# A change to a kernel

A Trainium2 kernel in Tile. Each change is traced through the code before it is run; then its result is given, and at the end why.

## The inputs

From the reference program:

~~~python
D_MODEL = 1024
BATCH = 1
SEQ = 512
DEPTH = 1
CHUNK = 128
SGU_WIDTH = D_MODEL
SGU_GROUPS = 4
SGU_GROUP_DIM = SGU_WIDTH // SGU_GROUPS
RET_HEADS = 4
RET_QK_DIM = 256
RET_V_DIM = 256
RET_WIDTH = RET_HEADS * RET_V_DIM
D_FF = 2816
ROPE_BASE = 10000.0
NORM_EPS = 1e-6
IN_WIDTHS = (SGU_WIDTH, SGU_WIDTH, RET_HEADS * RET_QK_DIM, RET_HEADS * RET_QK_DIM,
             RET_WIDTH, RET_WIDTH, D_MODEL, D_MODEL)
IN_WIDTH = sum(IN_WIDTHS)
kernel_name = "hybrid_sgu_retention_macaron_block"
_drawn_inputs = setup_inputs
def setup_inputs(seed: int = 0) -> dict:
    key = jax.random.key(seed)
    ks = jax.random.split(key, 24)
    L, D = DEPTH, D_MODEL
    def nrm(k, shape, scale):
        return jax.random.normal(k, shape, jnp.float32) * scale
    base_logit = jnp.log(2.0 ** (5.0 + jnp.arange(RET_HEADS, dtype=jnp.float32)) - 1.0)
    return {
        "x": nrm(ks[0], (BATCH, SEQ, D), 1.0),
        "ffn1_norm": 1.0 + nrm(ks[1], (L, D), 0.02),
        "ffn1_w_gate": nrm(ks[2], (L, D, D_FF), D ** -0.5),
        "ffn1_w_up": nrm(ks[3], (L, D, D_FF), D ** -0.5),
        "ffn1_w_down": nrm(ks[4], (L, D_FF, D), D_FF ** -0.5),
        "mix_norm": 1.0 + nrm(ks[5], (L, D), 0.02),
        "w_in": nrm(ks[6], (L, D, IN_WIDTH), D ** -0.5),
        "b_in": nrm(ks[7], (L, IN_WIDTH), 0.02),
        "sgu_norm_g": 1.0 + nrm(ks[8], (L, SGU_WIDTH), 0.02),
        "sgu_norm_b": nrm(ks[9], (L, SGU_WIDTH), 0.02),
        "sgu_w_s": nrm(ks[10], (L, SGU_GROUPS, CHUNK, CHUNK), CHUNK ** -0.5),
        "sgu_b_s": 1.0 + nrm(ks[11], (L, SGU_GROUPS, CHUNK), 0.1),
        "ret_decay_logit": jnp.broadcast_to(base_logit, (L, 2, RET_HEADS)) + nrm(ks[12], (L, 2, RET_HEADS), 0.05),
        "w_branch_a": nrm(ks[13], (L, SGU_WIDTH, D), SGU_WIDTH ** -0.5),
        "w_branch_b": nrm(ks[14], (L, RET_WIDTH, D), RET_WIDTH ** -0.5),
        "w_out": nrm(ks[15], (L, D, D), D ** -0.5),
        "ffn2_norm": 1.0 + nrm(ks[16], (L, D), 0.02),
        "ffn2_w_gate": nrm(ks[17], (L, D, D_FF), D ** -0.5),
        "ffn2_w_up": nrm(ks[18], (L, D, D_FF), D ** -0.5),
        "ffn2_w_down": nrm(ks[19], (L, D_FF, D), D_FF ** -0.5),
        "final_norm": 1.0 + nrm(ks[20], (D,), 0.02),
    }
def setup_inputs(seed=0):
    import zlib
    import numpy as np
    out = dict(_drawn_inputs(seed))
    spreads = {}
    factors = {'ffn1_norm': 5.317,
     'mix_norm': 3.243,
     'b_in': 3.532,
     'sgu_norm_g': 71.14,
     'sgu_norm_b': 65.517,
     'ffn2_norm': 31.209,
     'final_norm': 25.865,
     'sgu_b_s': 12.9,
     'ret_decay_logit': 4.048}
    for name, (base, spread) in spreads.items():
        noise = np.random.default_rng([zlib.crc32(name.encode()), seed]).standard_normal(out[name].shape)
        drawn = base * np.exp(spread * noise) if base else spread * noise
        out[name] = __import__('jax').numpy.asarray(drawn.astype(out[name].dtype))
    for name, factor in factors.items():
        out[name] = (out[name] * factor).astype(out[name].dtype)
    return out
~~~

## The kernel

This version passes the check below. Parts that the changes do not touch are left out, as marked.

~~~python
from contextlib import ExitStack
import numpy as np
import concourse.bass as bass
import concourse.tile as tile
from concourse import mybir
from concourse._compat import with_exitstack
F32 = mybir.dt.float32
F32R = mybir.dt.float32r
BF16 = mybir.dt.bfloat16
AF = mybir.ActivationFunctionType
ALU = mybir.AluOpType
P = 128
WARM = 9
S = 512
D = 1024
KT = D // P
DFF = 2816
NF = DFF // P
HEADS = 4
NT = S // P
CHUNK = 128
GROUPS = 4
EPS = 1e-6
# ... lines 24 to 35 stand in the diff
    sc = ctx.enter_context(tc.tile_pool(name="sc", bufs=6))
    sm = ctx.enter_context(tc.tile_pool(name="sm", bufs=2))
    const = ctx.enter_context(tc.tile_pool(name="const", bufs=1))
    ps = ctx.enter_context(tc.tile_pool(name="ps", bufs=8, space=bass.MemoryType.PSUM))
    dram = ctx.enter_context(tc.tile_pool(name="dram", bufs=1, space=bass.MemoryType.DRAM))
    def A(name, dt=F32R):
        return act.tile([P, S], dt, tag="act", name=name)
    def T(name):
        return sc.tile([P, S], F32, tag="t", name=name)
    def PS(name):
        return ps.tile([P, S], F32, tag="ps", name=name)
    cols = const.tile([P, C_N], F32, name="cols")
    ones = const.tile([P, P], F32, name="ones")
# ... lines 49 to 51 left out
    ident = const.tile([P, P], F32, name="ident")
# ... lines 53 to 55 left out
    neghalf = const.tile([P, NT], F32, name="neghalf")
    nc.vector.memset(neghalf, -0.5)
    def split(src, name, lo_pool=None):
        hi = A(name + "_hi")
        nc.scalar.copy(hi, src)
        lo = A(name + "_lo") if lo_pool is None else lo_pool.tile([P, S], F32R, tag="lo", name=name + "_lo")
        nc.vector.tensor_tensor(out=lo, in0=src, in1=hi.bitcast(F32), op=ALU.subtract)
        return hi, lo
    def load_w(w, k0, nk, c0, nc_, name):
        raw = wp.tile([P, nk, nc_], F32, tag="raw", name=name + "_raw")
        nc.sync.dma_start(
            out=raw, in_=w[k0 * P:(k0 + nk) * P, c0:c0 + nc_].rearrange("(k p) c -> p k c", p=P))
        hi = wp.tile([P, nk, nc_], F32R, tag="whi", name=name + "_whi")
        nc.scalar.copy(hi, raw)
        lo = wp.tile([P, nk, nc_], F32R, tag="wlo", name=name + "_wlo")
        nc.vector.tensor_tensor(out=lo, in0=raw, in1=hi.bitcast(F32), op=ALU.subtract)
        return hi, lo
    def mm3(o, lhi, llo, rhi, rlo, first, last):
        nc.tensor.matmul(o, lhi, rhi, start=first, stop=False)
        nc.tensor.matmul(o, lhi, rlo, start=False, stop=False)
        nc.tensor.matmul(o, llo, rhi, start=False, stop=last)
    def proj(o, wt, j, acts, first=True, last=True):
        whi, wlo = wt
        n = len(acts)
        for k, (hi, lo) in enumerate(acts):
            mm3(o, whi[:, k, j * P:(j + 1) * P], wlo[:, k, j * P:(j + 1) * P], hi, lo,
                first and k == 0, last and k == n - 1)
    class Norm:
        def __init__(self, name):
            self.name, self.acc = name, None
        def add(self, src):
            sq = T(self.name + "_sq")
            self.ins = [nc.scalar.activation(sq, src, AF.Square).ins]
            if self.acc is not None:
                self.ins.append(nc.vector.tensor_tensor(out=sq, in0=sq, in1=self.acc, op=ALU.add).ins)
            self.acc = sq
        def behind(self):
            stack = ExitStack()
            for ins in self.ins:
                stack.enter_context(tc.issue_after(ins))
            return stack
        def stats(self, n):
            pt = PS(self.name + "_pss")
            pv = pt[:, 0:2 * NT].rearrange("p (j two) -> p j two", two=2)
            for j in range(NT):
                nc.tensor.matmul(pv[:, j, :], self.acc[:, j * P:(j + 1) * P], ones[:, 0:2], start=True, stop=True)
            var = sm.tile([P, NT], F32, tag="var", name=self.name + "_var")
            nc.vector.tensor_scalar(out=var, in0=pv[:, :, 0], scalar1=1.0 / n, scalar2=EPS, op0=ALU.mult, op1=ALU.add)
            tok = sm.tile([P, NT], F32, tag="tok", name=self.name + "_tok")
            nc.gpsimd.tensor_tensor(out=tok, in0=var, in1=neghalf, op=ALU.pow)
            tok_hi = sm.tile([P, NT], F32R, tag="tok_hi", name=self.name + "_tok_hi")
            nc.vector.tensor_copy(tok_hi, tok)
            tok_lo = sm.tile([P, NT], F32, tag="tok_lo", name=self.name + "_tok_lo")
            nc.vector.tensor_tensor(out=tok_lo, in0=tok, in1=tok_hi.bitcast(F32), op=ALU.subtract)
            self.diag = []
            for part, t in (("hi", tok_hi.bitcast(F32)), ("lo", tok_lo)):
                dg = A(self.name + "_diag_" + part)
                nc.vector.tensor_tensor(
                    out=dg.rearrange("p (j i) -> p j i", i=P),
                    in0=ident.unsqueeze(1).broadcast_to([P, NT, P]),
                    in1=t.unsqueeze(2).broadcast_to([P, NT, P]), op=ALU.mult)
                self.diag.append(dg)
            return tok
        def spread(self):
            pb = PS(self.name + "_pbc")
            nc.tensor.matmul(pb, ones_r, self.diag[0], start=True, stop=False)
            nc.tensor.matmul(pb, ones_r, self.diag[1], start=False, stop=True)
            return pb
        def spread_sb(self):
            bc = A(self.name + "_bc", F32)
            nc.scalar.copy(bc, self.spread())
            return bc
    def scaled_split(x, col, name):
        g = cols[:, col:col + 1]
        hi = A(name + "_hi")
        nc.scalar.activation(hi, x, AF.Copy, scale=g)
        lo = A(name + "_lo")
# ... lines 133 to 204 stand in the diff
            if p == 6 and aside is not None:
# ... lines 206 to 247 stand in the diff
    sin = hp.tile([P, S], F32, name="sin")
    bvr = hp.tile([P, D], F32, name="bvr")
    E = [hp.tile([P, EW], F32, name=f"E{hd}") for hd in range(HEADS)]
    def tables():
        with tc.issue_after(started[0]), tc.issue_after(started[1]), tc.issue_after(started[2]):
            nc.sync.dma_start(out=cos, in_=cos_d)
            nc.sync.dma_start(out=sin, in_=sin_d)
            nc.sync.dma_start(out=bvr, in_=rows_d[:, R_BVR:R_BVR + D].partition_broadcast(P))
            dec = hp.tile([P, 8], F32, name="dec")
            nc.sync.dma_start(out=dec, in_=rows_d[:, R_DEC:R_DEC + 8].partition_broadcast(P))
            lg = hp.tile([P, 8], F32, name="lg")
# ... lines 259 to 261 left out
            pl = hp.tile([P, 8], F32, name="lg_p")
# ... lines 263 to 269 left out
            for n in range(17, 1, -2):
                nc.vector.scalar_tensor_tensor(out=pl, in0=pl, scalar=1.0 / n, in1=s2, op0=ALU.add, op1=ALU.mult)
            nc.vector.scalar_tensor_tensor(out=pl, in0=pl, scalar=1.0, in1=s1, op0=ALU.add, op1=ALU.mult)
            nc.vector.tensor_scalar(out=lg, in0=dec, scalar1=0.0, scalar2=None, op0=ALU.min)
            nc.vector.scalar_tensor_tensor(out=lg, in0=pl, scalar=-2.0, in1=lg, op0=ALU.mult, op1=ALU.add)
            dd = wp.tile([P, 2, EW], F32, tag="raw", name="dd")
            dlt, dneg = dd[:, 0, :], dd[:, 1, :]
            nc.gpsimd.iota(dlt, pattern=[[1, EW]], base=-3 * P, channel_multiplier=-1, allow_small_or_imprecise_dtypes=True)
            nc.vector.tensor_scalar(out=dneg, in0=dlt, scalar1=-1.0, scalar2=0.0, op0=ALU.mult, op1=ALU.max)
            nc.vector.tensor_scalar(out=dlt, in0=dlt, scalar1=0.0, scalar2=None, op0=ALU.max)
            for hd in range(HEADS):
                t = E[hd]
# ... lines 282 to 291 stand in the diff
            k = k0 + i
            hi, lo = h2[k][0][:, j * P:(j + 1) * P], h2[k][1][:, j * P:(j + 1) * P]
            mm3(o, hi, lo, whi[:, i, :], wlo[:, i, :], first and i == 0, last and i == nk - 1)
    def tok_block(col, name, between=None):
        pv = [PS(name) for _ in range(NT)]
        for half in range(2):
            wt = load_w(w_in, 4 * half, 4, col, 512, f"{name}{half}")
            for j in range(NT):
                tok_proj(pv[j], wt, 0, 4, j, 4 * half, half == 0, half == 1)
            if half == 0 and between is not None:
# ... lines 302 to 337 stand in the diff
                c1, c2, op = (cos, sin, ALU.subtract) if j == 0 else (sin, cos, ALU.add)
                q1 = T(name + "c")
                nc.vector.scalar_tensor_tensor(out=q1, in0=tt[0], scalar=b1, in1=c1, op0=ALU.add, op1=ALU.mult)
                q2 = T(name + "s")
                nc.vector.scalar_tensor_tensor(out=q2, in0=tt[1], scalar=b2, in1=c2, op0=ALU.add, op1=ALU.mult)
                nc.vector.tensor_tensor(out=q1, in0=q1, in1=q2, op=op)
                res.append(split(q1, name))
            return res
        def scores(hd, q, k):
            pt = []
            for m in range(NT):
                po = PS("psc")
                ms = slice(m * P, (m + 1) * P)
# ... lines 351 to 354 left out
                nc.vector.scalar_tensor_tensor(out=t, in0=po, scalar=1.0 / 16, in1=E[hd][:, o:o + S],
                                               op0=ALU.mult, op1=ALU.mult)
                pt.append(split(t, "pt"))
            return pt
        def gate_r(hd, st=None):
            col = OFF_G + 256 * hd
            wt = load_w(w_in, 0, KT, col, 256, f"g{hd}")
            res = []
            for j in range(2):
                pg = PS("pg")
                proj(pg, wt, j, h2)
# ... lines 366 to 373 stand in the diff
            hv = 256 * (hd % 2)
            nrm = Norm("nr")
            pr = []
            for d in range(2):
                po = PS("pr")
                vs = slice(hv + P * d, hv + P * d + P)
                for m in range(NT):
                    mm3(po, v[m][0][:, vs], v[m][1][:, vs], pt[m][0], pt[m][1], m == 0, m == NT - 1)
                nrm.add(po)
                pr.append(po)
            return nrm, pr, g
        def r_out(st):
            nrm, pr, g = st
            rbc = nrm.spread_sb()
            for d in range(2):
                t = T("rt")
# ... lines 390 to 410 stand in the diff
                v = v_pair(hd // 2)
            pt = scores(hd, q, k)
            if hd > 0:
                st[0].stats(256)
            g = gate_r(hd, st)
        del q, k
    with ExitStack() as sctx:
        gp = sctx.enter_context(tc.tile_pool(name="gp", bufs=1))
        ws = gp.tile([P, GROUPS, CHUNK], F32, name="ws")
        nc.sync.dma_start(out=ws, in_=ws_d)
        rows = {}
        for nm, off, n in (("bv", R_BV, D), ("bs", R_BS, 512)):
            t = gp.tile([P, n], F32, name=nm)
            nc.sync.dma_start(out=t, in_=rows_d[:, off:off + n].partition_broadcast(P))
            rows[nm] = t
        vv = [[None, None] for _ in range(NT)]
        stats = gp.tile([P, NT, 2, nc.vector.BN_STATS_DIM], F32, name="stats")
        for half in range(2):
            pv = tok_block(OFF_V + 512 * half, "pva", (lambda: last_st[0].stats(256)) if half == 1 else None)
            if half == 0:
                last_st = pv_mm(HEADS - 1, v, pt, g)
                del v, pt, g
            else:
# ... lines 434 to 442 stand in the diff
        sg = gp.tile([P, D], F32, name="sg")
        nc.sync.dma_start(out=sg, in_=rows_d[:, R_SG:R_SG + D].partition_broadcast(P))
        sb = gp.tile([P, D], F32, name="sb")
        nc.sync.dma_start(out=sb, in_=rows_d[:, R_SB:R_SB + D].partition_broadcast(P))
        mv = gp.tile([P, NT, 2], F32, name="mv")
        for j in range(NT):
            nc.vector.bn_aggr(out=mv[:, j, :], in_=stats[:, j])
        vr = gp.tile([P, NT], F32, name="vr")
        nc.vector.tensor_scalar(out=vr, in0=mv[:, :, 1], scalar1=EPS, scalar2=None, op0=ALU.add)
        nc.gpsimd.tensor_tensor(out=vr, in0=vr, in1=neghalf, op=ALU.pow)
        def v_norm(half):
            hs = slice(512 * half, 512 * half + 512)
            for j in range(NT):
                t = vv[j][half]
                nc.vector.tensor_scalar(out=t, in0=t, scalar1=mv[:, j, 0:1], scalar2=vr[:, j:j + 1],
                                        op0=ALU.subtract, op1=ALU.mult)
                nc.vector.tensor_tensor(out=t, in0=t, in1=sg[:, hs], op=ALU.mult)
                nc.vector.tensor_tensor(out=t, in0=t, in1=sb[:, hs], op=ALU.add)
        us = {}
        def u_pair(p):
            wt = load_w(w_in, 0, KT, OFF_U + 256 * p, 256, f"u{p}")
            for j in range(2):
                i = 2 * p + j
# ... lines 466 to 473 stand in the diff
                i = 2 * p + j
                g_ = i // 2
                po = PS("psg")
                for n in range(NT):
                    nc.tensor.matmul(po[:, n * CHUNK:(n + 1) * CHUNK],
                                     vv[n][i // 4][:, (i % 4) * P:(i % 4 + 1) * P], ws[:, g_, :],
                                     start=True, stop=True)
                t = T("st")
                nc.vector.tensor_tensor(
                    out=t.rearrange("p (n c) -> p n c", c=CHUNK),
                    in0=po.rearrange("p (n c) -> p n c", c=CHUNK),
# ... lines 485 to 495 left out
        u_pair(3)
        s_pair(2)
        s_pair(3)
    mix = []
    for mp in range(4):
        tga = load_w(w_in, 0, KT, OFF_GA + 256 * mp, 256, f"ga{mp}")
        tgb = load_w(w_in, 0, KT, OFF_GB + 256 * mp, 256, f"gb{mp}")
        gates = []
        for off, wt in ((OFF_GA, tga), (OFF_GB, tgb)):
            for j in range(2):
# ... lines 506 to 513 stand in the diff
        for j in range(2):
            pa = PS("pa")
            proj(pa, ta, j, a)
            nc.vector.tensor_tensor(out=gates[j], in0=pa, in1=gates[j], op=ALU.mult)
        tb = load_w(wb, 0, KT, 256 * mp, 256, f"wb{mp}")
        for j in range(2):
            pb = PS("pb")
            proj(pb, tb, j, r)
            nc.vector.tensor_tensor(out=gates[2 + j], in0=pb, in1=gates[2 + j], op=ALU.mult)
# ... lines 523 to 624 stand in the diff
    ang = (np.arange(S, dtype=np.float32)[:, None] * theta[None, :]).astype(np.float32)
    return np.ascontiguousarray(np.cos(ang).T), np.ascontiguousarray(np.sin(ang).T)
def kernel(x, ffn1_norm, ffn1_w_gate, ffn1_w_up, ffn1_w_down, mix_norm, w_in, b_in,
           sgu_norm_g, sgu_norm_b, sgu_w_s, sgu_b_s, ret_decay_logit,
           w_branch_a, w_branch_b, w_out, ffn2_norm, ffn2_w_gate, ffn2_w_up, ffn2_w_down,
           final_norm):
    import concourse.bacc as bacc
    from concourse.bass_utils import run_bass_kernel_spmd as run
    c = np.ascontiguousarray
    def col(v):
# ... lines 635 to 656 stand in the diff
~~~

## The check

Each version is built for the chip and then run in the instruction-level simulator with its race detector on. The run must end, and the outputs must be finite and agree with the reference within bounds. A version can fail by a data race, a semaphore race, a deadlock, NaN or inf, wrong values, a read of memory that it has not written, or a refusal by the build. The simulator fills memory that was never written with NaN and refuses most reads of bytes that still belong to an earlier tile. Tile gives a tile its slot at its first write; tiles of one tag take their slots in the order in which the code first writes them, while other ready work may be reordered; a deadlock over slots is found when the kernel is built.

## Change 1, to the kernel above

~~~diff
--- before.py
+++ after.py
@@ -24,12 +24,12 @@
 ENGINES = {mybir.EngineType.PE, mybir.EngineType.SP, mybir.EngineType.Activation, mybir.EngineType.DVE, mybir.EngineType.Pool}
 EW = S + 3 * P
 OFF_U, OFF_V, OFF_Q, OFF_K, OFF_VR, OFF_G, OFF_GA, OFF_GB = (i * 1024 for i in range(8))
-C_G1, C_GM, C_G2, C_GF, C_B = 0, 8, 16, 24, 32
-C_N = 96
-R_BV, R_BVR, R_SG, R_SB, R_BS, R_DEC = 0, 1024, 2048, 3072, 4096, 4608
-R_N = 4616
+C_G1, C_GM, C_G2, C_B = 0, 8, 16, 24
+C_N = 88
+R_BV, R_BVR, R_SG, R_SB, R_BS, R_DEC, R_GF = 0, 1024, 2048, 3072, 4096, 4608, 4616
+R_N = 5640
 @with_exitstack
-def block_kernel(ctx, tc, xT, wg1, wu1, wd1, w_in, wa, wb, wo, wg2, wu2, wd2, cols_d, rows_d, ws_d, cos_d, sin_d, out):
+def block_kernel(ctx, tc, xT, xr, wg1, wu1, wd1, w_in, wa, wb, wo, wg2, wu2, wd2, cols_d, rows_d, ws_d, cos_d, sin_d, out):
     nc = tc.nc
     act = ctx.enter_context(tc.tile_pool(name="act", bufs=60))
     wp = ctx.enter_context(tc.tile_pool(name="wp", bufs=2))
@@ -133,72 +133,129 @@
         nc.vector.scalar_tensor_tensor(out=lo, in0=x, scalar=g, in1=hi.bitcast(F32), op0=ALU.mult, op1=ALU.subtract)
         return hi, lo
     started = []
-    def ffn(tag, x, h, norm, wg, wu, wd, on_x, first=None, last=None, last_weights=None, aside=None):
+    GT = NT // 2
+    GS = S // 2
+    class TokNorm:
+        def __init__(self, name, x):
+            self.name, self.x, self.xn = name, x, {}
+            self.ss = sm.tile([P, NT, 2], F32, tag="ss", name=name + "_ss")
+            self.tok = sm.tile([P, NT], F32, tag="tok", name=name + "_tok")
+        def add(self, j, half):
+            junk = T(self.name + "_sq")
+            nc.scalar.activation(junk, self.x[j][half], AF.Square, accum_out=self.ss[:, j, half:half + 1])
+        def stats(self, j0, n):
+            js = slice(j0, j0 + n)
+            var = sm.tile([P, NT], F32, tag="var", name=self.name + "_var")[:, 0:n]
+            nc.vector.tensor_tensor(out=var, in0=self.ss[:, js, 0], in1=self.ss[:, js, 1], op=ALU.add)
+            nc.vector.tensor_scalar(out=var, in0=var, scalar1=1.0 / D, scalar2=EPS, op0=ALU.mult, op1=ALU.add)
+            nc.gpsimd.tensor_tensor(out=self.tok[:, js], in0=var, in1=neghalf[:, 0:n], op=ALU.pow)
+        def scale(self, j0, n):
+            for half in range(2):
+                for j in range(j0, j0 + n):
+                    t = T(self.name + "_xn")
+                    nc.scalar.activation(t, self.x[j][half], AF.Copy, scale=self.tok[:, j:j + 1])
+                    self.xn[j, half] = t
+        def turn(self, g, col, h):
+            gs = slice(g * GS, (g + 1) * GS)
+            for mp in range(KT // 2):
+                pt = PS(self.name + "_pt")
+                for i in range(2):
+                    m = 2 * mp + i
+                    for jj in range(GT):
+                        nc.tensor.transpose(pt[:, (i * GT + jj) * P:(i * GT + jj + 1) * P],
+                                            self.xn[g * GT + jj, m // 4][:, (m % 4) * P:(m % 4 + 1) * P], ident)
+                for i in range(2):
+                    m = 2 * mp + i
+                    if g == 0:
+                        h.append((A(self.name + "_h_hi"), A(self.name + "_h_lo")))
+                    hi, lo = h[m]
+                    src = pt[:, i * GS:(i + 1) * GS]
+                    gm = cols[:, col + m:col + m + 1]
+                    nc.scalar.activation(hi[:, gs], src, AF.Copy, scale=gm)
+                    nc.vector.scalar_tensor_tensor(out=lo[:, gs], in0=src, scalar=gm, in1=hi[:, gs].bitcast(F32),
+                                                   op0=ALU.mult, op1=ALU.subtract)
+    def proj_group(o, wt, j, acts, g):
+        gs = slice(g * GS, (g + 1) * GS)
+        whi, wlo = wt
+        n = len(acts)
+        for k, (hi, lo) in enumerate(acts):
+            mm3(o[:, gs], whi[:, k, j * P:(j + 1) * P], wlo[:, k, j * P:(j + 1) * P], hi[:, gs], lo[:, gs],
+                k == 0, k == n - 1)
+    CHUNKS = [(0, 8), (8, 8), (16, 6)]
+    def ffn(tag, x, h, norm, wg, wu, wd, first, end, aside=None):
         bc = None
         hidden = {}
-        chunks = [(0, 8), (8, 8), (16, 6)]
         def weights(p):
             wgt = load_w(wg, 0, KT, p * 256, 256, f"{tag}g{p}")
-            with norm.behind() if p == 0 else ExitStack():
-                return wgt, load_w(wu, 0, KT, p * 256, 256, f"{tag}u{p}")
+            return wgt, load_w(wu, 0, KT, p * 256, 256, f"{tag}u{p}")
         def gate_up(p, wt):
             nonlocal bc
             pss = []
             for j in range(2):
                 pg = PS(f"{tag}pg")
                 proj(pg, wt[0], j, h)
-                if bc is None and j == 0:
+                if norm is not None and bc is None and j == 0:
                     norm.stats(D)
                 pu = PS(f"{tag}pu")
                 proj(pu, wt[1], j, h)
                 pss.append((pg, pu))
-                if bc is None:
+                if norm is not None and bc is None:
                     bc = norm.spread_sb()
             return pss
         def evacuate(p, pss):
             for j, (pg, pu) in enumerate(pss):
                 tgt = T(f"{tag}tg")
-                nc.vector.tensor_tensor(out=tgt, in0=pg, in1=bc, op=ALU.mult)
-                nc.scalar.activation(tgt, tgt, AF.Silu)
                 tut = T(f"{tag}tu")
-                nc.vector.tensor_tensor(out=tut, in0=pu, in1=bc, op=ALU.mult)
-                nc.vector.tensor_tensor(out=tut, in0=tut, in1=tgt, op=ALU.mult)
+                if norm is None:
+                    nc.scalar.activation(tgt, pg, AF.Silu)
+                    nc.vector.tensor_tensor(out=tut, in0=pu, in1=tgt, op=ALU.mult)
+                else:
+                    nc.vector.tensor_tensor(out=tgt, in0=pg, in1=bc, op=ALU.mult)
+                    nc.scalar.activation(tgt, tgt, AF.Silu)
+                    nc.vector.tensor_tensor(out=tut, in0=pu, in1=bc, op=ALU.mult)
+                    nc.vector.tensor_tensor(out=tut, in0=tut, in1=tgt, op=ALU.mult)
                 hidden[2 * p + j] = split(tut, f"{tag}hid")
         def down(c):
-            f0, nf = chunks[c]
+            f0, nf = CHUNKS[c]
             acts = [hidden.pop(f0 + i) for i in range(nf)]
-            for mp in range(4):
-                wt = load_w(wd, f0, nf, mp * 256, 256, f"{tag}d{c}_{mp}")
-                pd = [PS(f"{tag}pd") for _ in range(2)]
-                for j in range(2):
-                    proj(pd[j], wt, j, acts[:-2], last=False)
-                for j in range(2):
-                    whi, wlo = wt
-                    for i, (hi, lo) in enumerate(acts[-2:]):
-                        k = nf - 2 + i
-                        mm3(pd[j], whi[:, k, j * P:(j + 1) * P], wlo[:, k, j * P:(j + 1) * P], hi, lo, False, i == 1)
-                for j in range(2):
-                    m = 2 * mp + j
-                    nc.vector.scalar_tensor_tensor(out=x[m], in0=pd[j], scalar=0.5, in1=x[m], op0=ALU.mult, op1=ALU.add)
-                    if c == len(chunks) - 1:
-                        on_x(m)
-        p0 = 0
-        if first is not None:
-            with tc.manual_schedule(engines=ENGINES):
-                pss0 = first([(PS(f"{tag}pg"), PS(f"{tag}pu")) for _ in range(2)])
-                wt = weights(1)
-                for k in range(KT):
-                    norm.add(x[k])
-                pss = gate_up(1, wt)
-                for eng in (mybir.EngineType.SP, mybir.EngineType.Activation, mybir.EngineType.DVE):
-                    started.append([i for i in nc.cur_bb.bb.instructions if i.engine == eng][-1])
-            evacuate(0, pss0)
-            evacuate(1, pss)
-            p0 = 2
+            hf = nf // 2
+            for half in range(2):
+                pd = [PS(f"{tag}pd") for _ in range(NT)]
+                for kh in range(2):
+                    whi, wlo = load_w(wd, f0 + hf * kh, hf, 512 * half, 512, f"{tag}d{c}_{half}{kh}")
+                    for j in range(NT):
+                        js = slice(j * P, (j + 1) * P)
+                        for i in range(hf):
+                            hi, lo = acts[hf * kh + i]
+                            mm3(pd[j], hi[:, js], lo[:, js], whi[:, i, :], wlo[:, i, :],
+                                kh == 0 and i == 0, kh == 1 and i == hf - 1)
+                for j in range(NT):
+                    nc.vector.scalar_tensor_tensor(out=x[j][half], in0=pd[j], scalar=0.5, in1=x[j][half],
+                                                   op0=ALU.mult, op1=ALU.add)
+        def last_weights():
+            f0, nf = CHUNKS[2]
+            w = {}
+            for half in range(2):
+                for k0 in range(0, nf, 3):
+                    raw = wp.tile([P, 3, 512], F32, tag="raw", name="last_raw")
+                    nc.sync.dma_start(
+                        out=raw, in_=wd[(f0 + k0) * P:(f0 + k0 + 3) * P, 512 * half:512 * half + 512].rearrange(
+                            "(k p) c -> p k c", p=P))
+                    for i in range(3):
+                        w[half, k0 + i] = split(raw[:, i, :], "last")
+            return w
+        def last_part(w, acts, j, half):
+            js = slice(j * P, (j + 1) * P)
+            po = PS(f"{tag}pl")
+            nf = len(acts)
+            for k in range(nf):
+                mm3(po, acts[k][0][:, js], acts[k][1][:, js], *w[half, k], k == 0, k == nf - 1)
+            nc.vector.scalar_tensor_tensor(out=x[j][half], in0=po, scalar=0.5, in1=x[j][half], op0=ALU.mult, op1=ALU.add)
+        p0 = first(weights, gate_up, evacuate)
         for p in range(p0, NF // 2):
             wt = weights(p)
-            if last is not None and p == NF // 2 - 1:
-                last_w = last_weights(wd, *chunks[2])
+            if p == NF // 2 - 1:
+                last_w = last_weights()
             evacuate(p, gate_up(p, wt))
             if p == 4:
                 down(0)
@@ -206,42 +263,54 @@
                 aside()
             if p == 8:
                 down(1)
-        if last is None:
-            down(2)
-        else:
-            f0, nf = chunks[2]
-            last(last_w, [hidden.pop(f0 + i) for i in range(nf)])
-    x = [A(f"x{k}", F32) for k in range(KT)]
+        del h[:]
+        acts = [hidden.pop(CHUNKS[2][0] + i) for i in range(CHUNKS[2][1])]
+        end(lambda j, half: last_part(last_w, acts, j, half))
+    xf = [A(f"xf{k}", F32) for k in range(KT)]
+    x = None
     h = []
     norm = Norm("n1")
-    def first(pss):
-        warm = T("warm")
-        nc.vector.memset(warm[:, 0:S // 2], 0.0)
-        nc.scalar.activation(neghalf, neghalf, AF.Silu)
-        nc.vector.memset(neghalf, -0.5)
-        pw = PS("warm")
-        for _ in range(WARM):
-            nc.tensor.matmul(pw, warm[:, 0:P // 2].bitcast(BF16), warm[:, 0:S // 2].bitcast(BF16), start=True, stop=True)
-        for k in range(KT):
-            nc.sync.dma_start(out=x[k], in_=xT[k * P:(k + 1) * P, :])
-            if k == 0:
-                nc.sync.dma_start(out=cols, in_=cols_d)
-            raw = A("first_raw", F32)
-            for i, w in enumerate((wg1, wu1)):
-                nc.sync.dma_start(out=raw[:, 256 * i:256 * (i + 1)], in_=w[k * P:(k + 1) * P, 0:256])
-            h.append(scaled_split(x[k], C_G1 + k, "h1"))
-            whi, wlo = split(raw, "first")
-            for j in range(2):
-                for i in range(2):
-                    js = slice(256 * i + j * P, 256 * i + (j + 1) * P)
-                    mm3(pss[j][i], whi[:, js], wlo[:, js], *h[k], k == 0, k == KT - 1)
-        return pss
-    h2, norm2 = [], Norm("n2")
-    x_dram = dram.tile([D, S], F32, name="x_dram")
-    def on_x1(m):
-        h2.append(scaled_split(x[m], C_GM + m, "h2"))
-        norm2.add(x[m])
-        nc.sync.dma_start(out=x_dram[m * P:(m + 1) * P, :], in_=x[m])
+    def load_x(src):
+        t = [[A(f"x{j}{half}", F32) for half in range(2)] for j in range(NT)]
+        for j in range(NT):
+            for half in range(2):
+                nc.sync.dma_start(out=t[j][half], in_=src[j * P:(j + 1) * P, 512 * half:512 * half + 512])
+        return t
+    def first1(weights, gate_up, evacuate):
+        with tc.manual_schedule(engines=ENGINES):
+            pss = [(PS("apg"), PS("apu")) for _ in range(2)]
+            warm = T("warm")
+            nc.vector.memset(warm[:, 0:S // 2], 0.0)
+            nc.scalar.activation(neghalf, neghalf, AF.Silu)
+            nc.vector.memset(neghalf, -0.5)
+            pw = PS("warm")
+            for _ in range(WARM):
+                nc.tensor.matmul(pw, warm[:, 0:P // 2].bitcast(BF16), warm[:, 0:S // 2].bitcast(BF16), start=True, stop=True)
+            for k in range(KT):
+                nc.sync.dma_start(out=xf[k], in_=xT[k * P:(k + 1) * P, :])
+                if k == 0:
+                    nc.sync.dma_start(out=cols, in_=cols_d)
+                raw = A("first_raw", F32)
+                for i, w in enumerate((wg1, wu1)):
+                    nc.sync.dma_start(out=raw[:, 256 * i:256 * (i + 1)], in_=w[k * P:(k + 1) * P, 0:256])
+                h.append(scaled_split(xf[k], C_G1 + k, "h1"))
+                whi, wlo = split(raw, "first")
+                for j in range(2):
+                    for i in range(2):
+                        js = slice(256 * i + j * P, 256 * i + (j + 1) * P)
+                        mm3(pss[j][i], whi[:, js], wlo[:, js], *h[k], k == 0, k == KT - 1)
+            wt = weights(1)
+            for k in range(KT):
+                norm.add(xf[k])
+            ps1 = gate_up(1, wt)
+            for eng in (mybir.EngineType.SP, mybir.EngineType.Activation, mybir.EngineType.DVE):
+                started.append([i for i in nc.cur_bb.bb.instructions if i.engine == eng][-1])
+        del xf[:]
+        evacuate(0, pss)
+        evacuate(1, ps1)
+        return 2
+    h2 = []
+    x_dram = dram.tile([S, D], F32, name="x_dram")
     hctx = ExitStack()
     hp = hctx.enter_context(tc.tile_pool(name="hp", bufs=1))
     cos = hp.tile([P, S], F32, name="cos")
@@ -282,10 +351,52 @@
                 nc.vector.tensor_scalar(out=t, in0=dlt, scalar1=lg[:, hd:hd + 1], scalar2=None, op0=ALU.mult)
                 nc.vector.scalar_tensor_tensor(out=t, in0=dneg, scalar=lg[:, 4 + hd:5 + hd], in1=t, op0=ALU.mult, op1=ALU.add)
                 nc.scalar.activation(t, t, AF.Exp)
-    ffn("a", x, h, norm, wg1, wu1, wd1, on_x1, first, aside=tables)
-    del h, x
+    xd = [None]
+    class X:
+        def __getitem__(self, j):
+            if xd[0] is None:
+                with tc.issue_after(started[0]):
+                    xd[0] = load_x(xr)
+            return xd[0][j]
+    early = {}
     def bias(col):
         return cols[:, C_B + col // P:C_B + col // P + 1]
+    def hand_over(tag, x, col, h, parts, part, keep):
+        n = TokNorm(tag, x)
+        def block(g, half):
+            for j in range(g * GT, (g + 1) * GT):
+                part(j, half)
+                n.add(j, half)
+                if keep is not None:
+                    nc.sync.dma_start(out=keep[j * P:(j + 1) * P, 512 * half:512 * half + 512], in_=x[j][half])
+        with tc.manual_schedule(engines=ENGINES):
+            block(0, 0)
+            block(1, 0)
+            block(0, 1)
+            n.stats(0, GT)
+            n.scale(0, GT)
+            todo = parts()
+            block(1, 1)
+            n.turn(0, col, h)
+            n.stats(GT, GT)
+            n.scale(GT, GT)
+            for wt, po, j in todo:
+                proj_group(po, wt, j, h, 0)
+            n.turn(1, col, h)
+            for wt, po, j in todo:
+                proj_group(po, wt, j, h, 1)
+    def end1(part):
+        def parts():
+            early["q"] = [PS("q") for _ in range(2)]
+            early["k"] = [PS("k") for _ in range(2)]
+            res = []
+            for nm, off in (("q", OFF_Q), ("k", OFF_K)):
+                wt = load_w(w_in, 0, KT, off, 256, nm + "0")
+                res += [(wt, early[nm][j], j) for j in range(2)]
+            return res
+        hand_over("n2", xd[0], C_GM, h2, parts, part, x_dram)
+    ffn("a", X(), h, norm, wg1, wu1, wd1, first1, end1, aside=tables)
+    xd[0] = None
     def tok_proj(o, wt, j0, nk, j, k0, first, last):
         whi, wlo = wt
         for i in range(nk):
@@ -302,36 +413,24 @@
                 between()
         return pv
     a, r = [], []
-    q0 = load_w(w_in, 0, KT, OFF_Q, 256, "q0")
     with hctx:
-        bc = tok = None
         def v_pair(hp_):
             pv = tok_block(OFF_VR + 512 * hp_, "pv")
             out_ = []
             for j in range(NT):
                 t = T("vt")
-                nc.vector.scalar_tensor_tensor(out=t, in0=pv[j], scalar=tok[:, j:j + 1],
-                                               in1=bvr[:, 512 * hp_:512 * hp_ + 512], op0=ALU.mult, op1=ALU.add)
+                nc.vector.tensor_tensor(out=t, in0=pv[j], in1=bvr[:, 512 * hp_:512 * hp_ + 512], op=ALU.add)
                 out_.append(split(t, "v"))
             return out_
-        def rot(off, hd, name, between=None, wt=None):
-            nonlocal bc
+        def rot(off, hd, name):
             col = off + 256 * hd
-            if wt is None:
+            if hd == 0:
+                tt = early.pop(name)
+            else:
                 wt = load_w(w_in, 0, KT, col, 256, f"{name}{hd}")
-            tt = []
-            for j in range(2):
-                pq = PS(name)
-                proj(pq, wt, j, h2)
-                tt.append(pq)
-                if j == 0 and between is not None:
-                    between()
-            if bc is None:
-                bc = norm2.spread_sb()
-            for j in range(2):
-                t = T(name + "t")
-                nc.vector.tensor_tensor(out=t, in0=tt[j], in1=bc, op=ALU.mult)
-                tt[j] = t
+                tt = [PS(name) for _ in range(2)]
+                for j in range(2):
+                    proj(tt[j], wt, j, h2)
             b1, b2 = bias(col), bias(col + P)
             res = []
             for j in range(2):
@@ -366,8 +465,7 @@
                 if j == 0 and st is not None:
                     r_out(st)
                 t = A("g", F32)
-                nc.vector.tensor_tensor(out=t, in0=pg, in1=bc, op=ALU.mult)
-                nc.scalar.activation(t, t, AF.Silu, bias=bias(col + P * j))
+                nc.scalar.activation(t, pg, AF.Silu, bias=bias(col + P * j))
                 res.append(t)
             return res
         def pv_mm(hd, v, pt, g):
@@ -390,21 +488,10 @@
                 nc.vector.tensor_tensor(out=t, in0=pr[d], in1=rbc, op=ALU.mult)
                 nc.vector.tensor_tensor(out=t, in0=t, in1=g[d], op=ALU.mult)
                 r.append(split(t, "r"))
-        def stats2():
-            nonlocal tok
-            tok = norm2.stats(D)
         st = v = None
         for hd in range(HEADS):
-            if hd == 0:
-                q = rot(OFF_Q, hd, "q", stats2, q0)
-            else:
-                q = rot(OFF_Q, hd, "q")
-            if hd == 0:
-                with norm2.behind():
-                    k0 = load_w(w_in, 0, KT, OFF_K, 256, "k0")
-                k = rot(OFF_K, hd, "k", wt=k0)
-            else:
-                k = rot(OFF_K, hd, "k")
+            q = rot(OFF_Q, hd, "q")
+            k = rot(OFF_K, hd, "k")
             if hd > 0:
                 st = pv_mm(hd - 1, v, pt, g)
             if hd % 2 == 0:
@@ -434,9 +521,7 @@
                 r_out(last_st)
             for j in range(NT):
                 t = A("va", F32)
-                nc.vector.scalar_tensor_tensor(out=t, in0=pv[j], scalar=tok[:, j:j + 1],
-                                               in1=rows["bv"][:, 512 * half:512 * half + 512],
-                                               op0=ALU.mult, op1=ALU.add)
+                nc.vector.tensor_tensor(out=t, in0=pv[j], in1=rows["bv"][:, 512 * half:512 * half + 512], op=ALU.add)
                 nc.scalar.activation(t, t, AF.Gelu)
                 nc.vector.bn_stats(out=stats[:, j, half, :], in_=t)
                 vv[j][half] = t
@@ -466,8 +551,7 @@
                 pu = PS("pu")
                 proj(pu, wt, j, h2)
                 t = A("ut", F32)
-                nc.vector.tensor_tensor(out=t, in0=pu, in1=bc, op=ALU.mult)
-                nc.scalar.activation(t, t, AF.Gelu, bias=bias(OFF_U + P * i))
+                nc.scalar.activation(t, pu, AF.Gelu, bias=bias(OFF_U + P * i))
                 us[i] = t
         def s_pair(p):
             for j in range(2):
@@ -506,8 +590,7 @@
                 pg = PS("pgt")
                 proj(pg, wt, j, h2)
                 t = T("gt")
-                nc.vector.tensor_tensor(out=t, in0=pg, in1=bc, op=ALU.mult)
-                nc.scalar.activation(t, t, AF.Sigmoid, bias=bias(off + P * (2 * mp + j)))
+                nc.scalar.activation(t, pg, AF.Sigmoid, bias=bias(off + P * (2 * mp + j)))
                 gates.append(t)
         ta = load_w(wa, 0, KT, 256 * mp, 256, f"wa{mp}")
         pas = []
@@ -523,102 +606,47 @@
             nc.vector.tensor_tensor(out=gates[j], in0=gates[j], in1=gates[2 + j], op=ALU.add)
             mix.append(split(gates[j], "mix"))
     del a, r, h2
-    x = []
-    for k in range(KT):
-        t = A(f"xb{k}", F32)
-        nc.sync.dma_start(out=t, in_=x_dram[k * P:(k + 1) * P, :])
-        x.append(t)
-    h3, norm3 = [], Norm("n3")
-    for mp in range(4):
-        wt = load_w(wo, 0, KT, 256 * mp, 256, f"wo{mp}")
-        for j in range(2):
-            m = 2 * mp + j
-            po = PS("po")
-            proj(po, wt, j, mix)
-            nc.vector.tensor_tensor(out=x[m], in0=po, in1=x[m], op=ALU.add)
-            h3.append(scaled_split(x[m], C_G2 + m, "h3"))
-            norm3.add(x[m])
-    del mix
-    lp = ctx.enter_context(tc.tile_pool(name="lp", bufs=6))
-    def last_weights(wd, f0, nf):
-        w = {}
-        for cp in range(2):
-            for k0 in range(0, nf, 3):
-                raw = wp.tile([P, 3, 512], F32, tag="raw", name="last_raw")
-                nc.sync.dma_start(out=raw, in_=wd[(f0 + k0) * P:(f0 + k0 + 3) * P, 512 * cp:512 * cp + 512].rearrange(
-                    "(k p) c -> p k c", p=P))
-                for i in range(3):
-                    w[cp, k0 + i] = split(raw[:, i, :], "last", lp if cp else None)
-        return w
-    def last(w, acts):
-        nf = len(acts)
-        HS = S // 2
-        nt = NT // 2
-        class Half:
-            def __init__(self, half):
-                self.hs = slice(half * HS, (half + 1) * HS)
-                self.acc = T("n4_acc")[:, 0:HS]
-                self.sqs = [self.acc]
-                self.xg = wp.tile([P, KT, HS], F32, tag="raw", name="n4_xg")
-            def down(self, ms, split_k=True):
-                pd = {m: PS("bpd")[:, 0:HS] for m in ms}
-                for ks in (range(nf - 2), range(nf - 2, nf)) if split_k else (range(nf),):
-                    for m in ms:
-                        cs = slice((m % 4) * P, (m % 4 + 1) * P)
-                        for k in ks:
-                            whi, wlo = w[m // 4, k]
-                            mm3(pd[m], whi[:, cs], wlo[:, cs], acts[k][0][:, self.hs], acts[k][1][:, self.hs],
-                                k == 0, k == nf - 1)
-                for m in ms:
-                    xm = x[m][:, self.hs]
-                    nc.vector.scalar_tensor_tensor(out=xm, in0=pd[m], scalar=0.5, in1=xm, op0=ALU.mult, op1=ALU.add)
-                    if m == 0:
-                        nc.scalar.activation(self.acc, xm, AF.Square)
-                    else:
-                        sq = T("n4_sq")[:, 0:HS]
-                        nc.scalar.activation(sq, xm, AF.Square)
-                        if m < KT - 2:
-                            nc.vector.tensor_tensor(out=self.acc, in0=self.acc, in1=sq, op=ALU.add)
-                        else:
-                            self.sqs.append(sq)
-                    nc.scalar.activation(self.xg[:, m, :], xm, AF.Copy, scale=cols[:, C_GF + m:C_GF + m + 1])
-            def stats(self):
-                pt = PS("n4_pss")
-                pv = pt[:, 0:2 * nt].rearrange("p (j two) -> p j two", two=2)
-                for j in range(nt):
-                    js = slice(j * P, (j + 1) * P)
-                    for i, sq in enumerate(self.sqs):
-                        nc.tensor.matmul(pv[:, j, :], sq[:, js], ones[:, 0:2], start=i == 0, stop=i == 2)
-                var = sm.tile([P, NT], F32, tag="var", name="n4_var")[:, 0:nt]
-                nc.vector.tensor_scalar(out=var, in0=pv[:, :, 0], scalar1=1.0 / D, scalar2=EPS,
-                                        op0=ALU.mult, op1=ALU.add)
-                tok = sm.tile([P, NT], F32, tag="tok", name="n4_tok")[:, 0:nt]
-                nc.gpsimd.tensor_tensor(out=tok, in0=var, in1=neghalf[:, 0:nt], op=ALU.pow)
-                self.diag = T("n4_diag")[:, 0:HS]
-                nc.vector.tensor_tensor(
-                    out=self.diag.rearrange("p (j i) -> p j i", i=P), in0=ident.unsqueeze(1).broadcast_to([P, nt, P]),
-                    in1=tok.unsqueeze(2).broadcast_to([P, nt, P]), op=ALU.mult)
-            def store(self):
-                pb = PS("n4_pbc")[:, 0:HS]
-                nc.tensor.matmul(pb, ones, self.diag, start=True, stop=True)
-                for m in range(0, KT, 2):
-                    y = self.xg[:, m:m + 2, :]
-                    nc.vector.tensor_tensor(out=y, in0=y, in1=pb.unsqueeze(1).broadcast_to([P, 2, HS]), op=ALU.mult)
-                    nc.sync.dma_start(out=out[m * P:(m + 2) * P, self.hs].rearrange("(k p) c -> p k c", p=P), in_=y)
-        with tc.manual_schedule(engines=ENGINES):
-            h0, h1 = Half(0), Half(1)
-            h0.down(range(0, 4))
-            for m in range(4, KT, 2):
-                h0.down(range(m, m + 2))
-            h1.down(range(0, 2))
-            h0.stats()
-            h1.down(range(2, 4))
-            h0.store()
-            h1.down(range(4, 6))
-            h1.down(range(6, 8), False)
-            h1.stats()
-            h1.store()
-    ffn("b", x, h3, norm3, wg2, wu2, wd2, None, last=last, last_weights=last_weights)
+    x = load_x(x_dram)
+    wos = {}
+    h3 = []
+    def wo_part(j, half):
+        js = slice(j * P, (j + 1) * P)
+        po = PS("po")
+        for kh in range(2):
+            if (half, kh) not in wos:
+                wos[half, kh] = load_w(wo, 4 * kh, 4, 512 * half, 512, f"wo{half}{kh}")
+        for k in range(KT):
+            whi, wlo = wos[half, k // 4]
+            mm3(po, mix[k][0][:, js], mix[k][1][:, js], whi[:, k % 4, :], wlo[:, k % 4, :], k == 0, k == KT - 1)
+        nc.vector.tensor_tensor(out=x[j][half], in0=po, in1=x[j][half], op=ALU.add)
+    pss0 = [(PS("bpg"), PS("bpu")) for _ in range(2)]
+    def parts2():
+        res = []
+        for i, w in enumerate((wg2, wu2)):
+            wt = load_w(w, 0, KT, 0, 256, f"b{i}0")
+            res += [(wt, pss0[j][i], j) for j in range(2)]
+        return res
+    hand_over("n3", x, C_G2, h3, parts2, wo_part, None)
+    del mix[:]
+    def first2(weights, gate_up, evacuate):
+        evacuate(0, pss0)
+        return 1
+    def end2(part):
+        n = TokNorm("n4", x)
+        gf = wp.tile([P, D], F32, tag="raw", name="gf")
+        nc.sync.dma_start(out=gf, in_=rows_d[:, R_GF:R_GF + D].partition_broadcast(P))
+        for j in range(NT):
+            for half in range(2):
+                part(j, half)
+                n.add(j, half)
+            n.stats(j, 1)
+            for half in range(2):
+                hs = slice(512 * half, 512 * half + 512)
+                y = T("y")
+                nc.vector.scalar_tensor_tensor(out=y, in0=x[j][half], scalar=n.tok[:, j:j + 1], in1=gf[:, hs],
+                                               op0=ALU.mult, op1=ALU.mult)
+                nc.sync.dma_start(out=out[j * P:(j + 1) * P, hs], in_=y)
+    ffn("b", x, h3, None, wg2, wu2, wd2, first2, end2)
 def _tables():
     d = 256
     theta = (np.float32(10000.0) ** (-np.arange(0, d, 2, dtype=np.float32) / np.float32(d))).astype(np.float32)
@@ -635,22 +663,23 @@
         return np.asarray(v).reshape(-1, P).T
     cos, sin = _tables()
     arrays = {
-        "xT": c(np.asarray(x)[0].T),
+        "xT": c(np.asarray(x)[0].T), "xr": c(np.asarray(x)[0]),
         "wg1": c(ffn1_w_gate[0]), "wu1": c(ffn1_w_up[0]), "wd1": c(ffn1_w_down[0]),
         "w_in": c(w_in[0]), "wa": c(w_branch_a[0]), "wb": c(w_branch_b[0]), "wo": c(w_out[0]),
         "wg2": c(ffn2_w_gate[0]), "wu2": c(ffn2_w_up[0]), "wd2": c(ffn2_w_down[0]),
-        "cols": c(np.concatenate([col(ffn1_norm), col(mix_norm), col(ffn2_norm), col(final_norm), col(b_in)], axis=1)),
+        "cols": c(np.concatenate([col(ffn1_norm), col(mix_norm), col(ffn2_norm), col(b_in)], axis=1)),
         "rows": c(np.concatenate([np.asarray(b_in)[0, OFF_V:OFF_V + D], np.asarray(b_in)[0, OFF_VR:OFF_VR + D],
                                   np.asarray(sgu_norm_g)[0], np.asarray(sgu_norm_b)[0],
-                                  np.asarray(sgu_b_s)[0].reshape(-1), np.asarray(ret_decay_logit)[0].reshape(-1)]))[None],
+                                  np.asarray(sgu_b_s)[0].reshape(-1), np.asarray(ret_decay_logit)[0].reshape(-1),
+                                  np.asarray(final_norm).reshape(-1)]))[None],
         "ws": c(np.asarray(sgu_w_s)[0].transpose(2, 0, 1)),
         "cos": cos, "sin": sin,
     }
     nc = bacc.Bacc("TRN2", target_bir_lowering=False, num_devices=1)
     args = [nc.dram_tensor(f"in_{n}", a.shape, F32, kind="ExternalInput").ap() for n, a in arrays.items()]
-    out = nc.dram_tensor("out_y", (D, S), F32, kind="ExternalOutput").ap()
+    out = nc.dram_tensor("out_y", (S, D), F32, kind="ExternalOutput").ap()
     with tile.TileContext(nc) as tc:
         block_kernel(tc, *args, out)
     res = run(nc, [{f"in_{n}": np.asarray(a) for n, a in arrays.items()}], core_ids=[0])
     y = res.results[0]["out_y"]
-    return c(y.T)[None]
+    return c(y)[None]
~~~

### Trace

1. The diff in order.
   - Header: `C_GF` goes, `C_B` becomes 24, `C_N` 88, `R_GF` 4616, `R_N` 5640; argument `xr` is new.
   - `TokNorm`: `sm` tags `ss`, `tok`, `var`; `sc` tiles `_sq` and `_xn`; PSUM `_pt`; `A` tiles for h.
   - `proj_group`: half-width groups in one bank.
   - `ffn`: x is token-major (4 x 2 tiles of [P,512]), `down` has the hidden tiles stationary, and `last_weights` puts 24 tiles in `act`.
   - `first1`, `load_x`, and `x_dram` as [S,D].
   - `hand_over`, `end1`, `early` PSUM tiles.
   - Mixer: the products with bc and tok go.
   - Tail: `wo_part`, `parts2`, `first2`, `end2`; pool `lp` goes. Host: new arrays, output (S,D).

2. Constants. cols: three norms of 8 plus 8192/128 = 64 make 88, with the bias at 24. rows: 4 x 1024 + 512 + 8 = 4616, then 1024 more to 5640. `arrays` begins xT, xr, wg1, as the signature does. These agree.

3. When does a slot come free? In the passing mixer loop `tga`, `tgb`, `ta`, `tb` are four named weight tiles on two `whi` slots. Release must therefore follow the last accessor, not the Python name, so the dict `wos` does not pin slots.

4. `act`, 60 slots, ffn a. At `down(0)`: h 16, bc 1, x 8, hidden 10 x 2 = 20, total 45. At p=10 `last_weights` comes before the last evacuate: h 16 + x 8 + bc 1 + hidden 16..19 = 8 + w 24 = 57. The four tiles of hidden 20 and 21 would make 61. They are written only after `gate_up(10)`, the last reader of h, whose 16 tiles then come free. gate_up(10) itself writes PSUM only, so no cycle. In ffn b there is no bc, so it is looser.

5. `end1`: x 8, w 24, acts 12 = 44, plus h2 16 = 60 at the very worst. `n.turn(0,...)` follows `block(1, 1)`, the last use of w and acts, so they come free too.

6. Mixer: h2 16 + a 16 + r 16 + mix 12 = 60 at mp=3. The last mix tiles follow the last reads of h2, as before, and bc no longer takes a slot. The later `load_x(x_dram)` waits for those releases.

7. `sc`, 6 slots. `scale(0,GT)` writes 4 `_xn`; block(1,1) adds two junk tiles, total 6. Each junk tile dies at its own activation. `turn(0)` frees the four before `scale(GT,GT)`. Nothing waits in a ring.

8. `wp` in the second hand-over. block(0,0) loads wo00 and wo01; block(0,1) loads wo10 and wo11 after block(1,0) has been issued. Then `todo = parts()` writes two more `whi`/`wlo` pairs, while wo10 and wo11 are still read by `block(1, 1)`, later in the code. Could this lock under `manual_schedule`?
   - PE: block(1,1) matmuls follow block(0,1), and need wo10, wo11, mix and two banks.
   - ACT: scale(0), then the hi copy that waits for the slot.
   - DVE: stats, then the lo subtract that waits, then the evacuations of block(1,1).
   The banks: `pss0` is not written yet, and earlier `po` tiles were evacuated before the subtract. PE therefore finishes block(1,1) without DVE or ACT, and the slots free. With order held per engine no cycle forms. A total order over all engines would lock, but the argument `engines=ENGINES` points to per-engine order; the printed code does not settle it.

9. The same place in `end1`: the parts use `act` tiles, so the `wp` slots are free after p=10. The SP stores to x_dram precede the q and k loads and wait only for x.

10. PSUM. first1: pss 4, pg, pu, then pb, which is freed before the second pair; the maximum is 8, as before. hand_over: 4 `_pt`, then 4 early tiles, then 4 `_pt` that reuse freed banks. 8 banks suffice.

11. Flags in `proj_group`: group 0 ends at k=7 before group 1 starts with start=True. The Trainium skill (PSUM) states that this clears bits and not data, over the whole bank; group 0 is complete, so nothing is lost. The four transposes in one bank do not accumulate.

12. Layout in `turn`: destination (i*2+jj)*128, source slice i*256 of width 256, tokens g*256+jj*128. m=5 reads `xn[j,1][:, 128:256]`, feature 640, with column col+5. That is right. `hi` gets the product and `lo` the rest, with one PSUM operand per VectorE instruction.

13. `down`: stationary `hi[:, js]` is [f, tokens] and moving `whi[:, i, :]` is [f, 512], so the output is [tokens, 512], matching x[j][half]. Chunks of 8 give hf=4, 8 KiB per tile. `last_part` indexes w[half,k], k 0..5, all filled by k0 = 0 and 3.

14. First writes. `X.__getitem__` loads xr before the first `down`, and `end1` evaluates `xd[0]` afterwards. `ss` columns are written by `accum_out` before `stats` reads exactly those. x_dram is stored fully in end1 before `load_x(x_dram)`, and Tile tracks the DRAM tile. `early.pop` reads tiles that both groups wrote. `gf` is loaded before its use.

15. Values. Normalised xn carries the token scale, so dropping bc and tok in q, k, v, g, u and the gates is consistent, and biases are added to PSUM directly. `pu * Silu(pg)` is right for norm None. wo adds to the reloaded x. The final y = x*tok*gf is token-major, and the host drops its transpose.

16. GpSimd: `pow` works on SBUF slices of `var`, `tok` and `neghalf` in `TokNorm`, never PSUM. Legal.

17. Space: act 122880 + wp 49152 + sc 12288 + the main hp tiles 22528 = 206848 bytes, plus about 2.4 KiB of constants and small tiles, under about 208 KiB. Here the change adds only `ss` (two small slots) and takes 32 bytes off cols; `lp` is gone. Lines 49 to 55 and 259 to 269 are left out, but the baseline fits.

18. Weighing: slots, banks, indices, flags and values close. The riskiest access is the `whi` write of `parts2` before `block(1, 1)`; it closes because PE reaches those matmuls with free banks, with the builder's handling of the manual block as the residue. The forecast is a pass, with a slot deadlock as the likeliest alternative.

Verdict before the run: it passes the check (chance of passing: 70 in 100).

### Result

The version passed the check. It also gave the right result on a Trainium2 chip.

## Why change 1 passed

A near version deadlocked:

~~~text
DeadlockException: Deadlock detected!
Tile wo10_whi_5916 (needed by I-5917, InstTensorCopy from kernel.py::69) is waiting for a slot of tag 'whi' of pool 'wp' (bufs=2); all of that tag's slots are held by wo00_whi_5904, wo01_whi_5910.
Tile b00_raw_6058 (needed by I-6059, InstDMACopy from kernel.py::66) is waiting for a slot of tag 'raw' of pool 'wp' (bufs=2); all of that tag's slots are held by wo10_raw_5914, wo11_raw_5920.
If the tiles on a line above must be live at the same time, raise bufs= for their tag or give some of them another tag.
  line 678, in kernel: with tile.TileContext(nc) as tc:
~~~

From that version to this one:

~~~diff
--- before.py
+++ after.py
@@ -372,11 +372,11 @@
         with tc.manual_schedule(engines=ENGINES):
             block(0, 0)
+            block(1, 0)
             block(0, 1)
             n.stats(0, GT)
             n.scale(0, GT)
             todo = parts()
-            block(1, 0)
+            block(1, 1)
             n.turn(0, col, h)
-            block(1, 1)
             n.stats(GT, GT)
             n.scale(GT, GT)
@@ -608,9 +608,12 @@
     del a, r, h2
     x = load_x(x_dram)
-    wos = {(half, kh): load_w(wo, 4 * kh, 4, 512 * half, 512, f"wo{half}{kh}") for half in range(2) for kh in range(2)}
+    wos = {}
     h3 = []
     def wo_part(j, half):
         js = slice(j * P, (j + 1) * P)
         po = PS("po")
+        for kh in range(2):
+            if (half, kh) not in wos:
+                wos[half, kh] = load_w(wo, 4 * kh, 4, 512 * half, 512, f"wo{half}{kh}")
         for k in range(KT):
             whi, wlo = wos[half, k // 4]
~~~

The place most easily broken is `hand_over` when it runs with `wo_part`. Tags `raw`, `whi` and `wlo` of pool `wp` have two slots each, while output projection needs four weight tiles: wo00 and wo01 for half 0, wo10 and wo11 for half 1.

The near version placed `block(0, 1)` before `block(1, 0)`. The matmuls of `block(0, 1)` need wo10, wo10 needs a slot held by wo00 or wo01, and these are still to be read by `block(1, 0)`, later in the manual order. The message names this wait: wo10_whi_5916 waits on wo00_whi_5904 and wo01_whi_5910. The b00_raw_6058 line likely follows from it, since wo10_raw and wo11_raw hold the raw slots until their hi copies and lo subtracts have run.

Here `block(1, 0)` stands before `block(0, 1)`, and `if (half, kh) not in wos:` writes half 1's weights only at `block(0, 1)`. Both readers of half 0 are then past. `todo = parts()` still asks for the slots of wo10 and wo11 before `block(1, 1)` in the code, but those matmuls wait for nothing behind that request. Whether the block order or the late load alone would suffice is not run. The rule, two slots per tag freed after the last reader, comes from the code and the message.

The trace in hindsight. The forecast was right. Step 8 decided it: half 1 is loaded "after block(1,0) has been issued", and `block(1, 1)` can finish on PE with order kept per engine. That step rested on a reading of `manual_schedule` the printed code does not show; the pass settles that no slot cycle forms here.

Step 9 is false in "The SP stores to x_dram precede the q and k loads": with `keep` set, six of the eight stores do, but the two of `block(1, 1)` come after `todo = parts()`. They wait on x values whose parts need no q or k weight, so nothing breaks. Step 14 is false in "loads xr before the first `down`": `X.__getitem__` is first called inside `down(0)`, at its first `x[j][half]`, after the matmuls of half 0 in the code. The load still precedes the first read of x, so its conclusion stands. The recounts of 57, 60, 88, 5640 and 206848 hold. Step 17 leaned on left-out lines.

To carry over. When token blocks inside a manually ordered section share weights through a two-slot tag, check that every block reading the first pair comes before the first block that needs a tile of the next pair, and that the loads are written in that order.
